# A change to a kernel

A Trainium2 kernel in raw Bass. Each change is traced through the code before it is run; then its result is given, and at the end why.

## The inputs

From the reference program:

~~~python
D_MODEL = 2048
BATCH = 1
SEQ = 128
DEPTH = 1
DEC_BATCH = 1
DEC_SEQ = 128
PAST_LEN = 128
GRID_W = 64
GLA_W = D_MODEL // 2
CONV_W = D_MODEL - GLA_W
GLA_HEADS = 4
DV_HEAD = GLA_W // GLA_HEADS
DK_HEAD = DV_HEAD // 2
GLA_DK = GLA_HEADS * DK_HEAD
GATE_RANK = 16
GATE_TAU = 16.0
CHUNK = 64
CONV_K = 31
N_EXPERTS = 16
N_GROUPS = 4
EXPERTS_PER_GROUP = N_EXPERTS // N_GROUPS
TOP_K = 2
MOE_FF = D_MODEL // 2
EXPERT_BLOCK = 128
DEEPNORM_ALPHA = (2 * DEPTH) ** 0.25
DEEPNORM_BETA = (8 * DEPTH) ** -0.25
EPS = 1e-5
V_START = 2 * GLA_DK
V_END = V_START + GLA_W
SPLIT_POINTS = (GLA_DK, 2 * GLA_DK, V_END, V_END + GLA_W, V_END + GLA_W + GATE_RANK, V_END + GLA_W + 2 * GATE_RANK)
IN_COLS = SPLIT_POINTS[-1] + 2 * CONV_W
kernel_name = 'hybrid_gla_conformer_moe_diffusion_step'
~~~

The reference program's inputs, by name, type and shape:

~~~text
x_prompt: float32 [1, 128, 2048]
x_sample: float32 [1, 128, 2048]
state_gla: float32 [1, 1, 2, 4, 128, 256]
c: float32 [1, 2048]
c_ctx: float32 [2048]
w_mod: float32 [1, 2048, 12288]
b_mod: float32 [1, 12288]
w_in: float32 [1, 2048, 5152]
w_gate_up: float32 [1, 2, 16, 512]
b_gate: float32 [1, 2, 512]
gla_norm_g: float32 [1, 1024]
w_dw: float32 [1, 31, 1024]
b_dw: float32 [1, 1024]
conv_ln_g: float32 [1, 1024]
conv_ln_b: float32 [1, 1024]
w_out: float32 [1, 2048, 2048]
ln1_g: float32 [1, 2048]
ln1_b: float32 [1, 2048]
ln2_g: float32 [1, 2048]
ln2_b: float32 [1, 2048]
w_router: float32 [2048, 16]
b_router: float32 [16]
w_e_gate: float32 [1, 16, 2048, 1024]
w_e_up: float32 [1, 16, 2048, 1024]
w_e_down: float32 [1, 16, 1024, 2048]
~~~

## The kernel

This version passes the check below. Parts that the changes do not touch are left out, as marked.

~~~python
from contextlib import ExitStack
import concourse.bass as bass
from concourse import mybir
ALU = mybir.AluOpType
ACT = mybir.ActivationFunctionType
F32 = mybir.dt.float32
I32 = mybir.dt.int32
U32 = mybir.dt.uint32
AX = mybir.AxisListType
P = 128
G = 2
D = 2048
KT = D // P
BANK = 512
NQ = D // BANK
HEADS, DK, DV = 4, 128, 256
HALF = 64
CAP = 128
BLK = 32
NBLK = CAP // BLK
GLA_W = CONV_W = 1024
CC = CONV_W // P
TAPS, PAD = 31, 15
RANK = 16
NE, NGRP, PER = 16, 4, 4
FF = 1024
FT = FF // P
EPS = 1e-5
ALPHA = 2.0 ** 0.25
TAU = 16.0
QSCALE = DK ** -0.5
SLOTS = 8
UNIT = 2048
SEG_UNITS = KT
PASS_UNITS = 8
PASSES_IN = 5
PASS_COL = (4128, 3104, 0, 1024, 2048)
Z_COL = 3072
GATE_BANKS = {1: (1, 2), 0: (2, 3)}
U_BANKS = (5, 6, 0, 5)
BACK_BANKS = ((6, 0), (1, 6))
H2T_BANKS = (0, 1, 2, 7)
STEP_UNITS = 24
PRE_UNITS = 6 * SEG_UNITS + (PASSES_IN + 2) * PASS_UNITS
MAX_EXTRA = G * P * 2 // (CAP + 1)
NSTEP = NE + MAX_EXTRA
C_ID, C_INCF, C_RESTF, C_INCB, C_RESTB, C_BEFORE, C_ONES, C_IOTA, C_SEL = [P * i for i in range(9)]
C_SUM = C_SEL + 8 * P
C_KEY = C_SUM + 2
C_J = C_KEY + 32
C_EXP = C_J + 16 * MAX_EXTRA
C_OFF = C_EXP + NSTEP + 1
C_END = C_OFF + NSTEP + 1
def hybrid_step(nc, x_prompt, x_sample, state_gla, c, c_ctx, w_mod, b_mod, w_in, w_gate_up, b_gate,
# ... lines 55 to 57 left out
    with ExitStack() as ctx:
        def sb(name, shape, dt=F32):
            return ctx.enter_context(nc.sbuf_tensor(name, shape, dt))
        def sem(name):
            return ctx.enter_context(nc.semaphore(name))
        ps = [ctx.enter_context(nc.psum_tensor(f"bank{i}", [P, BANK], F32)) for i in range(8)]
# ... lines 64 to 66 left out
        arena = sb("arena", [P, 5 * 2048])
        work = sb("work", [P, 10720])
        const = sb("const", [P, C_END])
# ... lines 70 to 81 left out
        rt = sb("rt", [P, 14, 32])
        extra = sb("extra", [P, 10, NE * MAX_EXTRA])
        steps = sb("steps", [P, 5, NSTEP + 1], I32)
        def part(t, at, *dims):
            n = 1
            for d in dims:
                n *= d
            v = t[:, at:at + n]
            if len(dims) == 2:
                return v.rearrange("p (a b) -> p a b", a=dims[0])
            if len(dims) == 3:
                return v.rearrange("p (a b c) -> p a b c", a=dims[0], b=dims[1])
            return v
# ... lines 95 to 108 left out
        acc = part(arena, 4096, G, D)
# ... lines 110 to 112 left out
        wselT = part(arena, 8448, G, P)
# ... lines 114 to 123 left out
        UW = P + 2 * PAD
# ... lines 125 to 130 left out
        XT = part(work, 0, KT, CAP)
        ye = part(work, 2048, NBLK, BANK)
# ... lines 133 to 136 left out
        yf = part(hT[:, :, :].rearrange("p k t -> p (k t)"), 0, D)
# ... lines 138 to 143 left out
        before = const[:, C_BEFORE:C_BEFORE + P]
        ones = const[:, C_ONES:C_ONES + P]
        iota = const[:, C_IOTA:C_IOTA + P]
        pick = lambda g, q: const[:, C_SEL + (2 * q + g) * P:C_SEL + (2 * q + g + 1) * P]
        key4 = const[:, C_KEY:C_KEY + 32]
        slot = [sem(f"slot{i}") for i in range(SLOTS)]
        used = sem("weights_used")
# ... lines 151 to 172 left out
        g1_in, mod2_in, row2 = [sem(n) for n in ("g1_broadcast", "ln1_mod_broadcast", "ln1_mod_rows")]
        m_ev, ln_v, ln_s, xn_rdy, h2_rdy, h2T_ps, h2T_v, h2T_s, lg_ps = [sem(n) for n in (
            "m_evacuated", "ln1_var", "ln1_sd", "x_normed", "h2_ready", "h2T_ps", "h2T_dve", "h2T_act", "logits_ps")]
        lmax, lexp, sel_rdy, rk_ps, tab_rdy = [sem(n) for n in (
            "logit_max", "logit_exp", "selected", "rank_ps", "steps_ready")]
        dch, ach = sem("dve_chain"), sem("act_chain")
        st_onehot, st_sel, st_gath, st_wTp, st_wN, st_wT, st_xv = [sem(n) for n in (
            "step_onehot", "step_weights", "step_gather_ps", "step_wT_ps", "step_wN", "step_wT", "step_x")]
        st_cmb, st_add = sem("step_combine_ps"), sem("step_added")
        bk_hs, bk_h, bk_hTp, bk_hT, bk_y, bk_yf = [sem(n) for n in (
            "block_silu", "block_h", "block_hT_ps", "block_hT", "block_y", "block_y_by_slot")]
        x1_rdy, added, g2_ps, g2_ev, t_g2f, t_base, t_mul, t_var, t_sd, t_nrm, t_gain, out_s = [sem(n) for n in (
# ... lines 185 to 189 left out
        def pass_bank(p, i):
            return (4 * p + i) % 7
        def pass_end(p):
            return 2 * SEG_UNITS + PASS_UNITS + 2 * PASS_UNITS * p - (1 if p else 0)
        def seg_slice(q):
            return slice(32 * q, 32 * q + 32)
        def for_steps(eng, expert, blocks, full):
            eng.wait_ge(tab_rdy, 1)
            with eng.Fori(0, NSTEP) as t:
                go = eng.value_load(steps[0:1, 3, bass.ds(t, 1)], min_val=0, max_val=1)
                with eng.If(go > 0):
                    nb = eng.value_load(steps[0:1, 1, bass.ds(t, 1)], min_val=1, max_val=NBLK)
                    b0 = eng.value_load(steps[0:1, 2, bass.ds(t, 1)], min_val=0, max_val=NBLK * NSTEP)
                    expert(t, b0)
                    for v in range(1, NBLK + 1):
                        with eng.If(nb == v):
                            if v < NBLK:
                                blocks(t, b0, v)
                            else:
                                full(t, b0)
        block = ctx.enter_context(nc.Block())
        @block.sync
        def _(sp):
            n = 0
            def unit(dst, src):
                nonlocal n
                if n >= SLOTS:
                    sp.wait_ge(used, n - SLOTS + 1)
                sp.dma_start(dst, src).then_inc(slot[n % SLOTS], 16)
                n += 1
            def segment(s, kts=range(KT)):
                for kt in kts:
                    unit(ring[:, n % SLOTS, :], wmod2[kt * P:(kt + 1) * P, s * D:(s + 1) * D])
            def first_mod(qb):
                for s in range(2):
                    for u in range(4):
                        unit(ring[:, n % SLOTS, :].rearrange("p (i n) -> p i n", i=4),
                             wmod2[u * 512:(u + 1) * 512, s * D + qb * BANK:s * D + (qb + 1) * BANK]
                             .rearrange("(i p) n -> p i n", i=4))
            def wide_pass(w, col, us=range(PASS_UNITS), seg=None, kt0=0):
                for i, u in enumerate(us):
                    unit(ring[:, n % SLOTS, :].rearrange("p (i n) -> p i n", i=2),
                         w[u * 256:(u + 1) * 256, col:col + 1024].rearrange("(i p) n -> p i n", i=2))
                    if seg is not None:
                        segment(seg, [kt0 + i])
            first_mod(0)
# ... lines 236 to 242 left out
            wide_pass(wout2, 0)
            wide_pass(wout2, 1024)
            segment(5)
            def expert(t, e):
                for i in range(STEP_UNITS):
                    sl = i % SLOTS
                    r = i // 2
                    if i < 16:
                        w = w_e_gate if i % 2 == 0 else w_e_up
                        src = w[0, e, r * 256:(r + 1) * 256, :].rearrange("(i p) n -> p i n", i=2)
                        dst = ring[:, sl, :].rearrange("p (i n) -> p i n", i=2)
                    else:
                        src = w_e_down[0, e, (i - 16) * P:(i - 15) * P, :]
                        dst = ring[:, sl, :]
                    sp.wait_ge(used, t * STEP_UNITS + (PRE_UNITS + i - SLOTS + 1))
                    sp.dma_start(dst, src).then_inc(slot[sl], 16)
            with sp.Fori(0, NE) as e:
                expert(e, e)
            sp.wait_ge(tab_rdy, 1)
            with sp.Fori(0, MAX_EXTRA) as j:
                go = sp.value_load(steps[0:1, 3, bass.ds(j + NE, 1)], min_val=0, max_val=1)
                eo = sp.value_load(steps[0:1, 0, bass.ds(j + NE, 1)], min_val=0, max_val=NE - 1)
                with sp.If(go > 0):
                    expert(j + NE, eo)
        @block.gpsimd
        def _(pool):
            for t in (condT[:, :, :], modrow[:, :, :], lnrow[:, :, :], wgu, attnT, uT):
                nc.gpsimd.memset(t, 0.0).then_inc(s_zero, 1)
            nc.gpsimd.memset(zT, 1.0).then_inc(s_zero, 1)
            def gates(g):
                for d in range(2):
                    pool.wait_ge(gate_out, 4 * (1 - g) + 2 * d + 2)
                    nc.gpsimd.tensor_tensor(gg[:, g, d, :], gg[:, g, d, :], grelu[:, d, :], ALU.add).then_inc(gate_rdy, 1)
            def add_segment(s):
                pool.wait_ge(seg_out, s - 1)
                nc.gpsimd.tensor_tensor(modrow[:, s - 2, :], modrow[:, s - 2, :], segrow, ALU.add).then_inc(seg_add, 1)
            gates(1)
            pool.wait_ge(s_bmod, 32)
            add_segment(2)
            gates(0)
            add_segment(3)
            pool.wait_ge(xn_rdy, 2)
            pool.wait_ge(s_lnb, 32)
            for g in range(G):
                nc.gpsimd.tensor_tensor(xres[:, g, :], xres[:, g, :], lng, ALU.mult).then_inc(pch, 1)
            for g in range(G):
                pool.wait_ge(pch, g + 1)
                nc.gpsimd.tensor_tensor(xres[:, g, :], xres[:, g, :], lnb, ALU.add).then_inc(x1_rdy, 1)
            for g in range(G):
                pool.wait_ge(x1_rdy, g + 1)
                nc.gpsimd.tensor_scalar(xres[:, g, :], xres[:, g, :], ALPHA, None, ALU.mult).then_inc(pch, 1)
            pool.wait_ge(added, 1)
            for q in range(NQ):
                cs = slice(q * BANK, (q + 1) * BANK)
                pool.wait_ge(g2_ev, NQ + q + 1)
                nc.gpsimd.tensor_tensor(acc[:, 1, cs], acc[:, 1, cs], g2b[:, 1, cs], ALU.mult).then_inc(t_g2f, 1)
                pool.wait_ge(t_g2f, q + 1)
                pool.wait_ge(pch, 2 * G)
                nc.gpsimd.tensor_tensor(acc[:, 1, cs], acc[:, 1, cs], xres[:, 1, cs], ALU.add).then_inc(t_base, 1)
            pool.wait_ge(s_ln2, 32)
            pool.wait_ge(t_nrm, 1)
            nc.gpsimd.tensor_tensor(acc[:, 0, :], acc[:, 0, :], lng, ALU.mult).then_inc(t_gain, 1)
            pool.wait_ge(t_gain, 1)
            nc.gpsimd.tensor_tensor(acc[:, 0, :], acc[:, 0, :], lnb, ALU.add).then_inc(t_out[0], 1)
        @block.scalar
        def _(act):
            n = 0
            def link(ins):
                nonlocal n
                n += 1
                ins.then_inc(ach, 1)
                act.wait_ge(ach, n)
            act.dma_start(const[:, :], table).then_inc(s_const, 16)
            r128 = lambda a: a.rearrange("(k p) -> k p", p=P)
            act.dma_start(rows[0:16, :], r128(c_ctx)).then_inc(s_rows, 16)
            act.dma_start(rows[16:32, :], r128(c[0])).then_inc(s_rows, 16)
# ... lines 319 to 346 left out
            def evac(p, dst, func):
                act.wait_ge(used, pass_end(p))
                for g in range(G):
                    for hf in range(2):
                        nc.scalar.activation(dst[:, g, hf * BANK:(hf + 1) * BANK],
                                             ps[pass_bank(p, 2 * g + hf)][:, :], func).then_inc(ev[p], 1)
# ... lines 353 to 358 left out
            def gates(g, banks):
                if g == 0:
                    act.wait_ge(gate_rdy, 2)
                for d in range(2):
                    dst = gg[:, g, d, :]
                    act.wait_ge(gate_ps, 2 * (1 - g) + d + 1)
                    nc.scalar.activation(grelu[:, d, :], ps[banks[d]][:, :], ACT.Relu, scale=-1.0).then_inc(gate_out, 1)
                    link(nc.scalar.activation(dst, ps[banks[d]][:, :], ACT.Abs))
                    link(nc.scalar.activation(dst, dst, ACT.Exp, scale=-1.0))
                    nc.scalar.activation(dst, dst, ACT.Ln, bias=ones[:, 0:1]).then_inc(gate_out, 1)
            def segment_out(s):
                act.wait_ge(used, pass_end(2 * s - 2) + 1)
                if s == 3:
                    act.wait_ge(seg_add, 1)
                nc.scalar.copy(segrow, ps[7][:, :]).then_inc(seg_out, 1)
# ... lines 374 to 417 left out
            def broadcast(dst, place, signal):
                for g in range(G):
                    for q in range(NQ):
                        r = 32 * q + g
                        act.dma_start(dst[:, g, q * BANK:(q + 1) * BANK],
                                      modrow[r:r + 1, place, :].unsqueeze(1).broadcast_to([1, P, BANK])).then_inc(signal, 16)
            act.wait_ge(o_rdy, 8)
            act.wait_ge(cT_ps, 4)
# ... lines 426 to 431 left out
            for g in range(G):
                act.wait_ge(ln_v, g + 1)
                nc.scalar.activation(small[:, 40 + g:41 + g], small[:, 37 + 2 * g:38 + 2 * g], ACT.Sqrt,
                                     bias=small[:, 63:64]).then_inc(ln_s, 1)
                for b in range(2):
                    act.wait_ge(h2T_ps, 4 * g + 2 * b + 2)
                    nc.scalar.copy(hT[:, 4 * (2 * b + 1):4 * (2 * b + 2), g * P:(g + 1) * P],
                                   ps[H2T_BANKS[2 * b + 1]][:, :].rearrange("p (k t) -> p k t", k=4)).then_inc(h2T_s, 1)
            act.wait_ge(h2_rdy, 2)
            act.dma_start(lng, ln1_g[0].partition_broadcast(P)).then_inc(s_lnb, 16)
            act.dma_start(lnb, ln1_b[0].partition_broadcast(P)).then_inc(s_lnb, 16)
# ... lines 443 to 446 left out
            def expert(t, b0):
                pass
            def blocks(t, b0, v):
                act.wait_ge(used, t * STEP_UNITS + (PRE_UNITS + 16))
                for b in range(v):
                    if b >= 2:
# ... lines 453 to 455 left out
                act.wait_ge(st_wN, t + 1)
                nc.scalar.copy(wselT, wselN).then_inc(st_wT, 1)
                act.wait_ge(used, t * STEP_UNITS + (PRE_UNITS + 24))
                act.wait_ge(bk_yf, b0 * 64 + 64)
                for b in range(v):
                    nc.scalar.copy(ye[:, b, :], ps[4 + b][:, :]).then_inc(bk_y, 1)
                    act.wait_ge(bk_y, b0 + (b + 2))
                    for q in range(4):
                        act.dma_start(yf[seg_slice(b), q * BANK:(q + 1) * BANK],
                                      ye[seg_slice(q), b, :]).then_inc(bk_yf, 16)
            def full(t, b0):
                act.wait_ge(used, t * STEP_UNITS + (PRE_UNITS + 16))
                for hf in range(2):
                    if hf:
                        act.wait_ge(bk_h, b0 + 2)
                    nc.scalar.activation(hs1, ps[hf][:, :], ACT.Silu).then_inc(bk_hs, 2)
                act.wait_ge(st_cmb, t * 8 + 8)
                act.wait_ge(st_wN, t + 1)
                nc.scalar.copy(wselT, wselN).then_inc(st_wT, 1)
                act.wait_ge(used, t * STEP_UNITS + (PRE_UNITS + 24))
                for q in range(2):
                    nc.scalar.copy(yf[:, q * BANK:(q + 1) * BANK], ps[4 + q][:, :]).then_inc(bk_y, 2)
            for_steps(act, expert, blocks, full)
            act.wait_ge(x1_rdy, 2)
# ... lines 480 to 489 left out
            act.wait_ge(t_out[0], 1)
            act.dma_start(y_prompt[0], acc[:, 0, :]).then_inc(out_s, 16)
            for i in range(2):
                cs = slice(i * D // 2, (i + 1) * D // 2)
                act.wait_ge(t_out[1], i + 1)
                act.dma_start(y_sample[0, :, cs], acc[:, 1, cs]).then_inc(out_s, 16)
            act.wait_ge(out_s, 48)
        @block.tensor
        def _(pe):
# ... lines 499 to 501 left out
            def arrive():
                pe.wait_ge(slot[n % SLOTS], 16 * (n // SLOTS + 1))
# ... lines 504 to 510 left out
            last.then_inc(tap_ps, 1)
            def seg_units(bank, kts):
                nonlocal n
                for kt in kts:
                    arrive()
                    for q in range(NQ):
                        last = mm(ps[bank][seg_slice(q), :], condT[:, kt, :],
                                  ring[:, n % SLOTS, q * BANK:(q + 1) * BANK], start=(kt == 0), stop=(kt == KT - 1))
                    last.then_inc(used, 1)
                    n += 1
            def first_mod(qb):
                nonlocal n
                for s in range(2):
                    if qb:
                        pe.wait_ge(part_ev, 2 * qb - 1 + s)
                    for u in range(4):
                        arrive()
                        for i in range(4):
                            last = mm(ps[4 + s][seg_slice(i), :], condT[:, 4 * u + i, :],
                                      ring[:, n % SLOTS, i * BANK:(i + 1) * BANK], start=(u == 0), stop=(u == 3))
                        last.then_inc(used, 1)
                        n += 1
            def mod_columns(qb):
                if qb:
                    pe.wait_ge(col_rdy, qb)
                for s in range(2):
                    pe.wait_ge(part_ev, 2 * qb + s + 1)
                    for j in range(NQ):
                        c0 = 8 * s + 2 * j
                        last = mm(ps[6][:, c0:c0 + 2], modpart[:, s, j * P:(j + 1) * P], const[:, C_SUM:C_SUM + 2],
                                  start=True, stop=True)
                last.then_inc(col_ps, 1)
            def wide_pass(bank, us=range(PASS_UNITS), before=None, after=None):
                nonlocal n
                for u in us:
# ... lines 546 to 589 left out
            def gates(g, banks):
                for d in range(2):
                    mm(ps[banks[d]][:, :], zT[:, g * P:(g + 1) * P], wgu[:, d, :], start=True, stop=True).then_inc(gate_ps, 1)
            def u_transposed():
                pe.wait_ge(ev[1], 4)
                for i in range(G * CC):
                    g, cc = divmod(i, CC)
                    b = i // 4
                    if i == 12:
                        pe.wait_ge(uT_ev, 1)
                    last = tr(ps[U_BANKS[b]][:, (i % 4) * P:(i % 4 + 1) * P], uu[:, g, cc * P:(cc + 1) * P], ident)
                    if i % 4 == 3:
                        last.then_inc(uT_ps, 1)
# ... lines 603 to 646 left out
            def half_segment(k):
                seg_units(0, range(4 * k, 4 * k + 4))
            def decays(gi, g):
                if gi == 0:
# ... lines 651 to 667 left out
            def kv(g, chunk, signal):
                for d in range(2):
                    r = slice(HALF * chunk[d], HALF * chunk[d] + HALF)
                    for h in range(HEADS):
                        last = mm(ps[4 + 2 * d + h // 2][:, (h % 2) * DV:(h % 2 + 1) * DV],
                                  kdec[r, d, h * P:(h + 1) * P], vv[r, g, h * DV:(h + 1) * DV], start=True, stop=True)
                        if h % 2:
                            last.then_inc(signal, 1)
            def scores(gi, g):
                pe.wait_ge(a_rdy, 8 * (gi + 1))
                for d in range(2):
                    for h in range(HEADS):
                        last = mm(ps[2 + d][:, h * P:(h + 1) * P], kTt[:, d, h, :], qTt[:, d, h, :],
                                  start=True, stop=True)
                    last.then_inc(at_ps, 1)
                kv(g, (0, 1), kv_ps)
# ... lines 684 to 702 left out
            def conv_transposed(i):
                g = i // 2
                if i:
                    pe.wait_ge(cT_ev, 4 * i)
                for k in range(4):
                    cc = 4 * (i % 2) + k
                    last = tr(ps[1][:, k * P:(k + 1) * P], cn[:, g, cc * P:(cc + 1) * P], ident)
                last.then_inc(cT_ps, 1)
# ... lines 711 to 730 left out
                g, kt = divmod(i, 8)
                last = tr(ps[2 + i // 4][:, (i % 4) * P:(i % 4 + 1) * P], vv[:, g, kt * P:(kt + 1) * P], ident)
                if i % 4 == 3:
                    last.then_inc(yT_ps, 1)
            pe.wait_ge(yT_ev, 4)
            wide_pass([0, 1, 2, 3])
            wide_pass([4, 5, 6, 7])
            pe.wait_ge(m_ev, 4)
            seg_units(3, range(0, 8))
            for g in range(G):
                pe.wait_ge(h2_rdy, g + 1)
                for b in range(4):
                    if g:
                        pe.wait_ge((h2T_v, h2T_s)[b % 2], b // 2 + 1)
                    for i in range(4):
                        kt = 4 * b + i
                        last = tr(ps[H2T_BANKS[b]][:, i * P:(i + 1) * P], h2[:, g, kt * P:(kt + 1) * P], ident)
                    last.then_inc(h2T_ps, 1)
                seg_units(3, (range(8, 12), range(14, 16))[g])
                if g == 0:
                    pe.wait_ge(s_wr, 32)
                pe.wait_ge(h2T_v, 2 * (g + 1))
                pe.wait_ge(h2T_s, 2 * (g + 1))
                for kt in range(KT):
                    last = mm(ps[4][:, g * NE:(g + 1) * NE], hT[:, kt, g * P:(g + 1) * P], wr[:, kt, :],
                              start=(kt == 0), stop=(kt == KT - 1))
                last.then_inc(lg_ps, 1)
                if g == 0:
                    seg_units(3, range(12, 14))
            pe.wait_ge(sel_rdy, 1)
            s_g = [rt[:, 8, 0:NE], rt[:, 8, NE:2 * NE]]
            mm(ps[5][:, 0:NE], before, s_g[0], start=True, stop=True)
            mm(ps[5][:, NE:2 * NE], before, s_g[1], start=True, stop=False)
            mm(ps[5][:, NE:2 * NE], ones, s_g[0], start=False, stop=True)
            mm(ps[5][:, 32:48], ones, s_g[0], start=True, stop=False)
            last = mm(ps[5][:, 32:48], ones, s_g[1], start=False, stop=True)
            last.then_inc(rk_ps, 1)
            def unit_in(t, i):
                pe.wait_ge(slot[i % SLOTS], t * 48 + 16 * (PRE_UNITS // SLOTS + i // SLOTS + 1))
            def expert(t, b0):
                pe.wait_ge(st_onehot, t * 2 + 2)
                pe.wait_ge(st_add, t * 8 + 8)
                for kt in range(KT):
                    for g in range(G):
                        last = mm(ps[kt // 4][:, (kt % 4) * P:(kt % 4 + 1) * P],
                                  h2[:, g, kt * P:(kt + 1) * P], sel[:, g, :], start=(g == 0), stop=(g == 1))
                    if kt % 4 == 3:
                        last.then_inc(st_gath, 1)
                pe.wait_ge(st_sel, t + 1)
                pe.wait_ge(bk_y, b0 + 1)
                for g in range(G):
                    last = tr(ps[4][:, g * P:(g + 1) * P], wsel[:, g, :], ident)
                last.then_inc(st_wTp, 1)
                pe.wait_ge(st_xv, t * 4 + 4)
                pe.wait_ge(st_wN, t + 1)
            def combine(t, b0, last=False):
                pe.wait_ge(bk_yf, b0 * 64 + 64)
                pe.wait_ge(bk_y, b0 + 1)
                pe.wait_ge(st_wT, t + 1)
                for j in range(8):
                    g, q = divmod(j, 4)
                    if g and last:
                        pe.wait_ge(t_mul, q + 1)
                    elif g:
                        pe.wait_ge(st_add, t * 8 + (q + 9))
                    mm(ps[q][:, :], wselT[:, g, :], yf[:, q * BANK:(q + 1) * BANK], start=True, stop=True).then_inc(st_cmb, 1)
            def blocks(t, b0, v):
                for i in range(16):
# ... lines 799 to 846 left out
            for_steps(pe, expert, blocks, full)
            tl = pe.value_load(steps[0:1, 4, 0:1], min_val=NE, max_val=NSTEP)
            bl = pe.value_load(steps[0:1, 4, 1:2], min_val=NE, max_val=NBLK * NSTEP)
            pe.wait_ge(bk_y, bl + 1)
            for j in range(G * NQ):
                if j >= 2:
                    pe.wait_ge(g2_ev, j - 1)
                mm(ps[4 + j % 2][:, :], pick(j // NQ, j % NQ), modrow[:, 3, :], start=True, stop=True).then_inc(g2_ps, 1)
            pe.wait_ge(st_add, tl * 8 + 8)
            combine(tl, bl, last=True)
        @block.vector
        def _(dve):
            n = 0
            v = nc.vector
            def link(ins):
                nonlocal n
                n += 1
                ins.then_inc(dch, 1)
                dve.wait_ge(dch, n)
# ... lines 866 to 872 left out
            v.tensor_scalar(bcol[:, 1], ps[6][:, 72:88].rearrange("p (a c) -> p a c", a=NQ),
                            1.0, None, ALU.add).then_inc(bcol_rdy, 1)
            dve.wait_ge(bcol_rdy, 1)
            dve.wait_ge(tap_ps, 1)
            v.tensor_copy(tapT[:, :, :], ps[7][:, 0:256].rearrange("p (c k) -> p c k", c=CC)).then_inc(tap_rdy, 1)
            def parts_out(qb):
                if qb:
                    dve.wait_ge(col_ps, qb)
                for s in range(2):
                    dve.wait_ge(used, (10 * qb - 2 if qb else 0) + 4 * (s + 1))
                    v.tensor_copy(modpart[:, s, :], ps[4 + s][:, :]).then_inc(part_ev, 1)
# ... lines 884 to 893 left out
            for qb in range(NQ):
# ... lines 895 to 897 left out
                v.tensor_tensor(modcol[:, :, qb], ps[6][:, 0:16].rearrange("p (s j c) -> p s j c", s=2, j=NQ),
                                bcol[:, :, qb].unsqueeze(3).broadcast_to([P, 2, NQ, G]), ALU.add).then_inc(col_rdy, 1)
                dve.wait_ge(col_rdy, qb + 1)
                for j in range(NQ):
# ... lines 902 to 943 left out
            def gla(gi, g):
# ... lines 945 to 958 left out
                for d in range(2):
                    dve.wait_ge(at_ps, 2 * gi + d + 1)
                    v.copy_predicated(attnT[:, d], incl[d].bitcast(U32).unsqueeze(1).broadcast_to([P, HEADS, P]),
                                      ps[2 + d][:, :].rearrange("p (h t) -> p h t", h=HEADS)).then_inc(at_ev, 1)
                if g == 1:
# ... lines 964 to 981 left out
                for h in range(HEADS):
                    v.scalar_tensor_tensor(vv[:, g, h * DV:(h + 1) * DV], ps[2 + h // 2][:, (h % 2) * DV:(h % 2 + 1) * DV],
                                           small[:, 20 + 4 * g + h:21 + 4 * g + h], rs[:, g, h * DV:(h + 1) * DV],
                                           ALU.mult, ALU.mult).then_inc(o_rdy, 1)
            def segment_in(s, bank, units):
                dve.wait_ge(used, units)
                v.tensor_tensor(modrow[:, s - 2, :], ps[bank][:, :], modrow[:, s - 2, :], ALU.add).then_inc(seg_dve, 1)
            dve.wait_ge(ev[4], 4)
            gla(0, 1)
            dve.wait_ge(s_bmod, 32)
            segment_in(4, 0, pass_end(4) + 1 + SEG_UNITS)
            gla(1, 0)
            for i in range(4):
                g, b = divmod(i, 2)
                dve.wait_ge(yT_ps, i + 1)
                v.tensor_tensor(hT[:, 4 * b:4 * b + 4, g * P:(g + 1) * P],
                                ps[2 + i][:, :].rearrange("p (k t) -> p k t", k=4),
                                gcol[:, 0, 4 * b:4 * b + 4].unsqueeze(2).broadcast_to([P, 4, P]), ALU.mult).then_inc(yT_ev, 1)
            dve.wait_ge(s_ln, 64)
            dve.wait_ge(seg_dve, 1)
# ... lines 1002 to 1006 left out
            for p in range(2):
                dve.wait_ge(used, PRE_UNITS - SEG_UNITS + (p - 1) * PASS_UNITS)
                for g in range(G):
                    for hf in range(2):
                        q = 2 * p + hf
                        cs = slice(q * BANK, (q + 1) * BANK)
                        ins = v.tensor_tensor(g1b[:, g, cs], ps[4 * p + 2 * g + hf][:, :], g1b[:, g, cs], ALU.mult)
                        ins.then_inc(m_ev, 1)
                        dve.wait_ge(m_ev, 4 * p + 2 * g + hf + 1)
                        link(v.scalar_tensor_tensor(xres[:, g, cs], xres[:, g, cs], ALPHA, g1b[:, g, cs], ALU.mult, ALU.add))
                        v.bn_stats(stats[:, g, q, :], xres[:, g, cs]).then_inc(dch, 1)
                        n += 1
            dve.wait_ge(dch, n)
            for g in range(G):
                v.bn_aggr(small[:, 36 + 2 * g:38 + 2 * g], stats[:, g, :, :]).then_inc(ln_v, 1)
            for g in range(G):
                dve.wait_ge(ln_s, g + 1)
                link(v.reciprocal(small[:, 42 + g:43 + g], small[:, 40 + g:41 + g]))
                if g == 0:
                    dve.wait_ge(mod2_in, 256)
                link(v.scalar_tensor_tensor(h2[:, g, :], xres[:, g, :], small[:, 36 + 2 * g:37 + 2 * g],
                                            G2b[:, g, :], ALU.subtract, ALU.mult))
                v.scalar_tensor_tensor(h2[:, g, :], h2[:, g, :], small[:, 42 + g:43 + g], B2b[:, g, :],
                                       ALU.mult, ALU.add).then_inc(h2_rdy, 1)
                for b in range(2):
                    dve.wait_ge(h2T_ps, 4 * g + 2 * b + 1)
                    v.tensor_copy(hT[:, 8 * b:8 * b + 4, g * P:(g + 1) * P],
                                  ps[H2T_BANKS[2 * b]][:, :].rearrange("p (k t) -> p k t", k=4)).then_inc(h2T_v, 1)
            for g in range(G):
                v.tensor_scalar(xres[:, g, :], xres[:, g, :], small[:, 36 + 2 * g:37 + 2 * g],
                                small[:, 42 + g:43 + g], ALU.subtract, ALU.mult).then_inc(xn_rdy, 1)
            v.memset(acc, 0.0).then_inc(st_add, 8)
            v.memset(wselT, 0.0).then_inc(st_wT, 1)
            dve.wait_ge(h2_rdy, 2)
            v.memset(ye, 0.0).then_inc(bk_y, 1)
            segment_in(5, 3, PRE_UNITS)
            N8 = G * NGRP
            f = lambda i: rt[:, i, 0:32]
            f3 = lambda i: rt[:, i, 0:32].rearrange("p (a b) -> p a b", b=PER)
            f8 = lambda i: rt[:, 13, 8 * i:8 * i + 8]
            b4 = lambda a: a.unsqueeze(2).broadcast_to([P, a.shape[1], PER])
            bN = lambda a: a.unsqueeze(2).broadcast_to([P, G, NE])
            g16 = lambda i: rt[:, i, 0:32].rearrange("p (g e) -> p g e", g=G)
            dve.wait_ge(s_wr, 32)
            dve.wait_ge(lg_ps, 2)
            link(v.tensor_tensor(g16(0), ps[4][:, 0:32].rearrange("p (g e) -> p g e", g=G),
                                 br[:, :].unsqueeze(1).broadcast_to([P, G, NE]), ALU.add))
            link(v.tensor_reduce(small[:, 24:26], g16(0), AX.X, ALU.max))
            v.tensor_scalar(small[:, 44:46], small[:, 24:26], -1.0, None, ALU.mult).then_inc(lmax, 1)
            dve.wait_ge(lexp, 2)
            link(v.reciprocal(small[:, 54:56], small[:, 48:50]))
            link(v.tensor_tensor(g16(2), g16(1), bN(small[:, 54:56]), ALU.mult))
            def best(src, mx, key, hot):
                link(v.tensor_reduce(mx, src, AX.X, ALU.max))
                link(v.tensor_tensor(key, src, b4(mx), ALU.is_equal))
                link(v.tensor_tensor(key, key, key4[:, 0:4 * mx.shape[1]].rearrange("p (a b) -> p a b", b=PER), ALU.mult))
                link(v.tensor_reduce(f8(3)[:, 0:mx.shape[1]], key, AX.X, ALU.max))
                link(v.tensor_tensor(hot, key, b4(f8(3)[:, 0:mx.shape[1]]), ALU.is_equal))
            best(f3(2), f8(0), f3(3), f3(4))
            link(v.scalar_tensor_tensor(f(5), f(4), -4.0, f(2), ALU.mult, ALU.add))
            best(f3(5), f8(1), f3(3), f3(6))
            link(v.tensor_tensor(f8(0), f8(0), f8(1), ALU.add))
            grp = rt[:, 7, 0:8]
            best(f8(0).rearrange("p (a b) -> p a b", b=NGRP), small[:, 24:26],
                 rt[:, 3, 0:8].rearrange("p (a b) -> p a b", b=NGRP), grp.rearrange("p (a b) -> p a b", b=NGRP))
            link(v.tensor_tensor(f(4), f(4), f(6), ALU.add))
            v.tensor_tensor(f3(8), f3(4), b4(grp), ALU.mult).then_inc(sel_rdy, 1)
            dve.wait_ge(sel_rdy, 1)
            link(v.tensor_tensor(f(5), f(8), f(2), ALU.mult))
            link(v.tensor_reduce(small[:, 24:26], g16(5), AX.X, ALU.add))
            link(v.reciprocal(small[:, 26:28], small[:, 24:26]))
            link(v.tensor_tensor(g16(5), g16(5), bN(small[:, 26:28]), ALU.mult))
            dve.wait_ge(rk_ps, 1)
            link(v.scalar_tensor_tensor(f(7), ps[5][:, 0:32], 1.0, f(8), ALU.add, ALU.mult))
            link(v.tensor_scalar(f(7), f(7), -1.0, None, ALU.add))
            r20 = lambda i: extra[:, i, 0:NSTEP + 1]
            ex = lambda i: extra[:, i, :].rearrange("p (j e) -> p j e", j=MAX_EXTRA)
            exs = lambda i: extra[:, i, 0:MAX_EXTRA]
            jn = lambda a: a.unsqueeze(1).broadcast_to([P, MAX_EXTRA, NE])
            jrow = const[:, C_J:C_J + NE * MAX_EXTRA].rearrange("p (j e) -> p j e", j=MAX_EXTRA)
            cnt, ov = rt[:, 9, 0:NE], rt[:, 9, NE:2 * NE]
            link(v.tensor_copy(cnt, ps[5][:, 32:48]))
            def block_count(dst, src, base):
                link(v.tensor_scalar(dst, src, base + BLK + 0.5, 1.0, ALU.is_gt, ALU.add))
                for k in range(2, NBLK):
                    link(v.scalar_tensor_tensor(dst, src, base + k * BLK + 0.5, dst, ALU.is_gt, ALU.add))
            def prefix(a, b, width):
                sh = 1
                while sh < width:
                    link(v.tensor_copy(rt[:, b, 0:sh], rt[:, a, 0:sh]))
                    link(v.tensor_tensor(rt[:, b, sh:width], rt[:, a, sh:width], rt[:, a, 0:width - sh], ALU.add))
                    a, b, sh = b, a, 2 * sh
                return a
            link(v.memset(rt[:, 10, :], 0.0))
            block_count(rt[:, 10, 0:NE], cnt, 0.0)
            link(v.tensor_scalar(ov, cnt, CAP + 0.5, None, ALU.is_gt))
            link(v.tensor_copy(rt[:, 11, 0:NE], ov))
            cum = rt[:, prefix(11, 12, NE), 0:NE]
            link(v.tensor_tensor(ex(0), jn(cum), jrow, ALU.is_le))
            link(v.tensor_reduce(exs(1), ex(0), AX.X, ALU.add))
            link(v.tensor_tensor(ex(2), jn(iota[:, 0:NE]), exs(1).unsqueeze(2).broadcast_to([P, MAX_EXTRA, NE]),
                                 ALU.is_equal))
            link(v.tensor_tensor(ex(2), ex(2), jn(cnt), ALU.mult))
            link(v.tensor_reduce(exs(3), ex(2), AX.X, ALU.add))
            block_count(rt[:, 10, NE:NSTEP], exs(3), float(CAP))
            link(v.tensor_copy(steps[:, 1, :], rt[:, 10, 0:NSTEP + 1]))
            link(v.tensor_copy(exs(7), rt[:, 10, NE:NSTEP]))
            blocks_to = rt[:, prefix(10, 11, NSTEP), 0:NSTEP]
            link(v.memset(steps[:, 2, 0:1], 0))
            link(v.tensor_copy(steps[:, 2, 1:NSTEP + 1], blocks_to))
            link(v.tensor_copy(steps[:, 0, :], const[:, C_EXP:C_EXP + NSTEP + 1]))
            link(v.tensor_scalar(steps[:, 0, NE:NSTEP], exs(1), NE - 1.0, None, ALU.min))
            link(v.tensor_scalar(exs(5), exs(1), NE - 0.5, None, ALU.is_lt))
            link(v.tensor_reduce(extra[:, 6, 0:1], exs(5), AX.X, ALU.add))
            link(v.tensor_scalar(steps[:, 4, 0:1], extra[:, 6, 0:1], float(NE), None, ALU.add))
            link(v.tensor_tensor(exs(5), exs(5), exs(7), ALU.mult))
            link(v.tensor_reduce(extra[:, 6, 1:2], exs(5), AX.X, ALU.add))
            link(v.tensor_tensor(steps[:, 4, 1:2], extra[:, 6, 1:2], blocks_to[:, NE - 1:NE], ALU.add))
            link(v.memset(steps[:, 3, :], 1))
            v.tensor_scalar(steps[:, 3, NE:NSTEP], exs(1), NE - 0.5, None, ALU.is_lt).then_inc(tab_rdy, 1)
            dve.wait_ge(tab_rdy, 1)
            def select(t, e):
                for g in range(G):
                    v.tensor_scalar(sel[:, g, :], iota, const[:, bass.ds(t + C_OFF, 1)],
                                    rt[:, 7, bass.ds(e + g * NE, 1)], ALU.add, ALU.is_equal).then_inc(st_onehot, 1)
                dve.wait_ge(st_onehot, t * 2 + 2)
                for g in range(G):
                    last = v.tensor_scalar(wsel[:, g, :], sel[:, g, :], rt[:, 5, bass.ds(e + g * NE, 1)], None, ALU.mult)
                last.then_inc(st_sel, 1)
            def expert(t, b0):
                for i in range(4):
                    dve.wait_ge(st_gath, t * 4 + (i + 1))
                    v.tensor_copy(XT[:, 4 * i:4 * i + 4, :],
                                  ps[i][:, :].rearrange("p (k s) -> p k s", k=4)).then_inc(st_xv, 1)
                dve.wait_ge(st_wTp, t + 1)
                dve.wait_ge(st_wT, t + 1)
                v.tensor_copy(wselN, ps[4][:, 0:256].rearrange("p (g t) -> p g t", g=G)).then_inc(st_wN, 1)
                nxt = dve.value_load(steps[0:1, 0, bass.ds(t + 1, 1)], min_val=0, max_val=NE - 1)
                select(t + 1, nxt)
            def blocks(t, b0, nb):
                for b in range(nb):
                    dve.wait_ge(bk_hs, b0 + (b + 1))
                    if b >= 2:
                        dve.wait_ge(bk_hTp, b0 + (b - 1))
                    v.tensor_tensor(hh[:, b % 2, :], hs[:, b % 2, :], ps[b][:, 256:512], ALU.mult).then_inc(bk_h, 1)
                    if b >= 1:
                        hT_out(b0, b - 1)
                hT_out(b0, nb - 1)
                add(t)
            def full(t, b0):
# ... lines 1157 to 1160 left out
                    v.tensor_tensor(hh1, hs1, ps[2 + hf][:, :], ALU.mult).then_inc(bk_h, 2)
                    dve.wait_ge(bk_hTp, b0 + (2 * hf + 2))
                    v.tensor_copy(hTf[:, 4 * hf:4 * hf + 4, :],
                                  ps[4 + hf][:, :].rearrange("p (j t) -> p j t", j=4)).then_inc(bk_hT, 2)
                add(t)
                dve.wait_ge(used, t * STEP_UNITS + (PRE_UNITS + 24))
                for q in range(2, 4):
                    v.tensor_copy(yf[:, q * BANK:(q + 1) * BANK], ps[4 + q][:, :]).then_inc(bk_yf, 128)
            def add(t):
                for j in range(8):
                    g, q = divmod(j, 4)
                    cs = slice(q * BANK, (q + 1) * BANK)
                    dve.wait_ge(st_cmb, t * 8 + (j + 1))
                    v.tensor_tensor(acc[:, g, cs], ps[q][:, :], acc[:, g, cs], ALU.add).then_inc(st_add, 1)
            def hT_out(b0, b):
                dve.wait_ge(bk_hTp, b0 + (b + 1))
                v.tensor_copy(hTm[:, b], ps[4 + b][:, 0:256].rearrange("p (j t) -> p j t", j=2)).then_inc(bk_hT, 1)
            select(0, 0)
            v.memset(yf, 0.0).then_inc(bk_yf, 64)
            for_steps(dve, expert, blocks, full)
            v.memset(small[:, 62:63], 0.0).then_inc(added, 1)
            for q in range(NQ):
                cs = slice(q * BANK, (q + 1) * BANK)
                dve.wait_ge(g2_ev, q + 1)
                link(v.tensor_tensor(acc[:, 0, cs], acc[:, 0, cs], g2b[:, 0, cs], ALU.mult))
                dve.wait_ge(pch, 2 * G)
                link(v.tensor_tensor(acc[:, 0, cs], acc[:, 0, cs], xres[:, 0, cs], ALU.add))
            tl = dve.value_load(steps[0:1, 4, 0:1], min_val=NE, max_val=NSTEP)
            for g in range(G):
                for q in range(NQ):
                    j = NQ * g + q
                    cs = slice(q * BANK, (q + 1) * BANK)
                    if g:
                        dve.wait_ge(t_base, q + 1)
                    dve.wait_ge(st_cmb, tl * 8 + (j + 1))
                    v.tensor_tensor(g2b[:, g, cs], ps[q][:, :], g2b[:, g, cs], ALU.mult).then_inc(t_mul, 1)
                    dve.wait_ge(t_mul, j + 1)
                    link(v.tensor_tensor(acc[:, g, cs], g2b[:, g, cs], acc[:, g, cs], ALU.add))
                    link(v.bn_stats(stats[:, g, q, :], acc[:, g, cs]))
                v.bn_aggr(small[:, 36 + 2 * g:38 + 2 * g], stats[:, g, :, :]).then_inc(t_var, 1)
                if g == 0:
                    dve.wait_ge(t_sd, 1)
                    link(v.reciprocal(small[:, 42:43], small[:, 40:41]))
                    v.tensor_scalar(acc[:, 0, :], acc[:, 0, :], small[:, 36:37], small[:, 42:43],
                                    ALU.subtract, ALU.mult).then_inc(t_nrm, 1)
            dve.wait_ge(s_ln2, 32)
            dve.wait_ge(t_sd, 2)
            link(v.reciprocal(small[:, 43:44], small[:, 41:42]))
            for i in range(2):
                cs = slice(i * D // 2, (i + 1) * D // 2)
                link(v.scalar_tensor_tensor(acc[:, 1, cs], acc[:, 1, cs], small[:, 38:39], lng[:, cs], ALU.subtract, ALU.mult))
                v.scalar_tensor_tensor(acc[:, 1, cs], acc[:, 1, cs], small[:, 43:44], lnb[:, cs],
                                       ALU.mult, ALU.add).then_inc(t_out[1], 1)
_INS = ['x_prompt', 'x_sample', 'state_gla', 'c', 'c_ctx', 'w_mod', 'b_mod', 'w_in', 'w_gate_up', 'b_gate',
        'gla_norm_g', 'w_dw', 'b_dw', 'conv_ln_g', 'conv_ln_b', 'w_out', 'ln1_g', 'ln1_b', 'ln2_g', 'ln2_b',
        'w_router', 'b_router', 'w_e_gate', 'w_e_up', 'w_e_down']
_OUTS = [((1, 128, 2048), 'float32'), ((1, 128, 2048), 'float32'), ((1, 1, 2, 4, 128, 256), 'float32')]
def _constants():
    import numpy as np
    t = np.zeros((P, C_END), np.float32)
    s, m = np.arange(P)[:, None], np.arange(P)[None, :]
    same = s // HALF == m // HALF
    t[:, C_ID:C_ID + P] = s == m
# ... lines 1224 to 1234 left out
    t[:, C_KEY:C_KEY + 32] = np.tile([4, 3, 2, 1], 8)
    t[:, C_J:C_J + NE * MAX_EXTRA] = np.repeat(np.arange(MAX_EXTRA), NE)
    t[:, C_EXP:C_OFF] = np.minimum(np.arange(NSTEP + 1), NE - 1)
    t[:, C_OFF:C_END] = CAP * (np.arange(NSTEP + 1) >= NE)
    nf = D // 4
    omega = np.float32(1.0) / np.power(np.float32(10000.0), np.arange(nf, dtype=np.float32) / np.float32(nf))
    tok = np.arange(P)
    pr = (tok // 64).astype(np.float32)[:, None] * omega
    pc = (tok % 64).astype(np.float32)[:, None] * omega
    pos = np.concatenate([np.sin(pr), np.cos(pr), np.sin(pc), np.cos(pc)], axis=-1).astype(np.float32)
    return t, pos
def kernel(**inputs):
# ... lines 1247 to 1253 left out
    for name, a in [(n, inputs[n]) for n in _INS] + [("table", table), ("pos", pos)]:
        a = _np.ascontiguousarray(a)
        arrays[f"in_{name}_dram"] = a
        args.append(nc.dram_tensor(f"in_{name}_dram", a.shape, _mybir.dt.from_np(a.dtype), kind="ExternalInput").ap())
    for i, (shape, dtype) in enumerate(_OUTS):
        dt = _mybir.dt.from_np(_np.dtype(dtype))
        args.append(nc.dram_tensor(f"out_{i}_dram", shape, dt, kind="ExternalOutput").ap())
# ... lines 1261 to 1264 left out
~~~

## The check

Each version is built for the chip and then run in the instruction-level simulator with its race detector on. The run must end, and the outputs must be finite and agree with the reference within bounds. A version can fail by a data race, a semaphore race, a deadlock, NaN or inf, wrong values, a read of memory that it has not written, or a refusal by the build. The simulator fills memory that was never written with NaN and refuses most reads of bytes that still belong to an earlier tile.

## Change 1, to the kernel above

~~~diff
--- before.py
+++ after.py
@@ -258,7 +258,7 @@
                     sp.dma_start(dst, src).then_inc(slot[sl], 16)
             with sp.Fori(0, NE) as e:
                 expert(e, e)
-            sp.wait_ge(tab_rdy, 1)
+            sp.wait_ge(tab_rdy, 2)
             with sp.Fori(0, MAX_EXTRA) as j:
                 go = sp.value_load(steps[0:1, 3, bass.ds(j + NE, 1)], min_val=0, max_val=1)
                 eo = sp.value_load(steps[0:1, 0, bass.ds(j + NE, 1)], min_val=0, max_val=NE - 1)
@@ -281,6 +281,13 @@
             add_segment(2)
             gates(0)
             add_segment(3)
+            pool.wait_ge(ln_v, 2)
+            nc.gpsimd.memset(acc, 0.0).then_inc(st_add, 8)
+            nc.gpsimd.memset(wselT, 0.0).then_inc(st_wT, 1)
+            pool.wait_ge(h2_rdy, 2)
+            nc.gpsimd.memset(ye, 0.0).then_inc(bk_y, 1)
+            pool.wait_ge(lg_ps, 2)
+            nc.gpsimd.memset(yf, 0.0).then_inc(bk_yf, 64)
             pool.wait_ge(xn_rdy, 2)
             pool.wait_ge(s_lnb, 32)
             for g in range(G):
@@ -746,7 +753,7 @@
                         kt = 4 * b + i
                         last = tr(ps[H2T_BANKS[b]][:, i * P:(i + 1) * P], h2[:, g, kt * P:(kt + 1) * P], ident)
                     last.then_inc(h2T_ps, 1)
-                seg_units(3, (range(8, 12), range(14, 16))[g])
+                seg_units(3, (range(8, 10), range(10, 11))[g])
                 if g == 0:
                     pe.wait_ge(s_wr, 32)
                 pe.wait_ge(h2T_v, 2 * (g + 1))
@@ -755,8 +762,7 @@
                     last = mm(ps[4][:, g * NE:(g + 1) * NE], hT[:, kt, g * P:(g + 1) * P], wr[:, kt, :],
                               start=(kt == 0), stop=(kt == KT - 1))
                 last.then_inc(lg_ps, 1)
-                if g == 0:
-                    seg_units(3, range(12, 14))
+            seg_units(3, range(11, 16))
             pe.wait_ge(sel_rdy, 1)
             s_g = [rt[:, 8, 0:NE], rt[:, 8, NE:2 * NE]]
             mm(ps[5][:, 0:NE], before, s_g[0], start=True, stop=True)
@@ -1035,11 +1041,9 @@
             for g in range(G):
                 v.tensor_scalar(xres[:, g, :], xres[:, g, :], small[:, 36 + 2 * g:37 + 2 * g],
                                 small[:, 42 + g:43 + g], ALU.subtract, ALU.mult).then_inc(xn_rdy, 1)
-            v.memset(acc, 0.0).then_inc(st_add, 8)
-            v.memset(wselT, 0.0).then_inc(st_wT, 1)
-            dve.wait_ge(h2_rdy, 2)
-            v.memset(ye, 0.0).then_inc(bk_y, 1)
-            segment_in(5, 3, PRE_UNITS)
+            link(v.memset(steps[:, 2, 0:1], 0))
+            link(v.memset(steps[:, 3, 0:NE], 1))
+            link(v.tensor_copy(steps[:, 0, :], const[:, C_EXP:C_EXP + NSTEP + 1]))
             N8 = G * NGRP
             f = lambda i: rt[:, i, 0:32]
             f3 = lambda i: rt[:, i, 0:32].rearrange("p (a b) -> p a b", b=PER)
@@ -1076,10 +1080,10 @@
             link(v.tensor_reduce(small[:, 24:26], g16(5), AX.X, ALU.add))
             link(v.reciprocal(small[:, 26:28], small[:, 24:26]))
             link(v.tensor_tensor(g16(5), g16(5), bN(small[:, 26:28]), ALU.mult))
+            segment_in(5, 3, PRE_UNITS)
             dve.wait_ge(rk_ps, 1)
             link(v.scalar_tensor_tensor(f(7), ps[5][:, 0:32], 1.0, f(8), ALU.add, ALU.mult))
             link(v.tensor_scalar(f(7), f(7), -1.0, None, ALU.add))
-            r20 = lambda i: extra[:, i, 0:NSTEP + 1]
             ex = lambda i: extra[:, i, :].rearrange("p (j e) -> p j e", j=MAX_EXTRA)
             exs = lambda i: extra[:, i, 0:MAX_EXTRA]
             jn = lambda a: a.unsqueeze(1).broadcast_to([P, MAX_EXTRA, NE])
@@ -1097,34 +1101,35 @@
                     link(v.tensor_tensor(rt[:, b, sh:width], rt[:, a, sh:width], rt[:, a, 0:width - sh], ALU.add))
                     a, b, sh = b, a, 2 * sh
                 return a
-            link(v.memset(rt[:, 10, :], 0.0))
             block_count(rt[:, 10, 0:NE], cnt, 0.0)
-            link(v.tensor_scalar(ov, cnt, CAP + 0.5, None, ALU.is_gt))
-            link(v.tensor_copy(rt[:, 11, 0:NE], ov))
-            cum = rt[:, prefix(11, 12, NE), 0:NE]
-            link(v.tensor_tensor(ex(0), jn(cum), jrow, ALU.is_le))
-            link(v.tensor_reduce(exs(1), ex(0), AX.X, ALU.add))
-            link(v.tensor_tensor(ex(2), jn(iota[:, 0:NE]), exs(1).unsqueeze(2).broadcast_to([P, MAX_EXTRA, NE]),
-                                 ALU.is_equal))
-            link(v.tensor_tensor(ex(2), ex(2), jn(cnt), ALU.mult))
-            link(v.tensor_reduce(exs(3), ex(2), AX.X, ALU.add))
-            block_count(rt[:, 10, NE:NSTEP], exs(3), float(CAP))
-            link(v.tensor_copy(steps[:, 1, :], rt[:, 10, 0:NSTEP + 1]))
-            link(v.tensor_copy(exs(7), rt[:, 10, NE:NSTEP]))
-            blocks_to = rt[:, prefix(10, 11, NSTEP), 0:NSTEP]
-            link(v.memset(steps[:, 2, 0:1], 0))
-            link(v.tensor_copy(steps[:, 2, 1:NSTEP + 1], blocks_to))
-            link(v.tensor_copy(steps[:, 0, :], const[:, C_EXP:C_EXP + NSTEP + 1]))
-            link(v.tensor_scalar(steps[:, 0, NE:NSTEP], exs(1), NE - 1.0, None, ALU.min))
-            link(v.tensor_scalar(exs(5), exs(1), NE - 0.5, None, ALU.is_lt))
-            link(v.tensor_reduce(extra[:, 6, 0:1], exs(5), AX.X, ALU.add))
-            link(v.tensor_scalar(steps[:, 4, 0:1], extra[:, 6, 0:1], float(NE), None, ALU.add))
-            link(v.tensor_tensor(exs(5), exs(5), exs(7), ALU.mult))
-            link(v.tensor_reduce(extra[:, 6, 1:2], exs(5), AX.X, ALU.add))
-            link(v.tensor_tensor(steps[:, 4, 1:2], extra[:, 6, 1:2], blocks_to[:, NE - 1:NE], ALU.add))
-            link(v.memset(steps[:, 3, :], 1))
-            v.tensor_scalar(steps[:, 3, NE:NSTEP], exs(1), NE - 0.5, None, ALU.is_lt).then_inc(tab_rdy, 1)
-            dve.wait_ge(tab_rdy, 1)
+            link(v.tensor_copy(steps[:, 1, 0:NE], rt[:, 10, 0:NE]))
+            v.tensor_copy(steps[:, 2, 1:NE + 1], rt[:, prefix(10, 11, NE), 0:NE]).then_inc(tab_rdy, 1)
+            def extra_steps():
+                link(v.tensor_scalar(ov, cnt, CAP + 0.5, None, ALU.is_gt))
+                link(v.tensor_copy(rt[:, 11, 0:NE], ov))
+                cum = rt[:, prefix(11, 12, NE), 0:NE]
+                link(v.tensor_tensor(ex(0), jn(cum), jrow, ALU.is_le))
+                link(v.tensor_reduce(exs(1), ex(0), AX.X, ALU.add))
+                link(v.tensor_tensor(ex(2), jn(iota[:, 0:NE]), exs(1).unsqueeze(2).broadcast_to([P, MAX_EXTRA, NE]),
+                                     ALU.is_equal))
+                link(v.tensor_tensor(ex(2), ex(2), jn(cnt), ALU.mult))
+                link(v.tensor_reduce(exs(3), ex(2), AX.X, ALU.add))
+                link(v.memset(rt[:, 10, :], 0.0))
+                link(v.tensor_copy(rt[:, 10, 0:NE], steps[:, 1, 0:NE]))
+                block_count(rt[:, 10, NE:NSTEP], exs(3), float(CAP))
+                link(v.tensor_copy(steps[:, 1, NE:NSTEP], rt[:, 10, NE:NSTEP]))
+                link(v.tensor_copy(exs(7), rt[:, 10, NE:NSTEP]))
+                blocks_to = rt[:, prefix(10, 11, NSTEP), 0:NSTEP]
+                link(v.tensor_copy(steps[:, 2, NE + 1:NSTEP + 1], blocks_to[:, NE:NSTEP]))
+                link(v.tensor_scalar(steps[:, 0, NE:NSTEP], exs(1), NE - 1.0, None, ALU.min))
+                link(v.tensor_scalar(steps[:, 3, NE:NSTEP], exs(1), NE - 0.5, None, ALU.is_lt))
+                link(v.tensor_scalar(exs(5), exs(1), NE - 0.5, None, ALU.is_lt))
+                link(v.tensor_reduce(extra[:, 6, 0:1], exs(5), AX.X, ALU.add))
+                link(v.tensor_scalar(steps[:, 4, 0:1], extra[:, 6, 0:1], float(NE), None, ALU.add))
+                link(v.tensor_tensor(exs(5), exs(5), exs(7), ALU.mult))
+                link(v.tensor_reduce(extra[:, 6, 1:2], exs(5), AX.X, ALU.add))
+                v.tensor_tensor(steps[:, 4, 1:2], extra[:, 6, 1:2], blocks_to[:, NE - 1:NE], ALU.add).then_inc(tab_rdy, 1)
+                dve.wait_ge(tab_rdy, 2)
             def select(t, e):
                 for g in range(G):
                     v.tensor_scalar(sel[:, g, :], iota, const[:, bass.ds(t + C_OFF, 1)],
@@ -1176,7 +1181,7 @@
                 dve.wait_ge(bk_hTp, b0 + (b + 1))
                 v.tensor_copy(hTm[:, b], ps[4 + b][:, 0:256].rearrange("p (j t) -> p j t", j=2)).then_inc(bk_hT, 1)
             select(0, 0)
-            v.memset(yf, 0.0).then_inc(bk_yf, 64)
+            extra_steps()
             for_steps(dve, expert, blocks, full)
             v.memset(small[:, 62:63], 0.0).then_inc(added, 1)
             for q in range(NQ):
~~~

### Trace

1. The diff, hunk by hunk.
 - SP: the wait before the `MAX_EXTRA` loop goes from `tab_rdy` 1 to 2.
 - Pool: four memsets are added after `add_segment(3)`: `acc` (`st_add` +8) and `wselT` (`st_wT` +1) after `ln_v` 2, `ye` (`bk_y` +1) after `h2_rdy` 2, `yf` (`bk_yf` +64) after `lg_ps` 2.
 - PE: segment 5 into bank 3 is regrouped as 8-9, 10, then 11-15 after both logits.
 - DVE: the memsets leave, three early writes to `steps` appear, and `segment_in(5, 3, PRE_UNITS)` moves down to just before `rk_ps`.
 - DVE: the table is split. Entries for 16 experts come first, with `tab_rdy` 1. `extra_steps()` runs after `select(0, 0)`, with `tab_rdy` 2. `r20` is dropped.

2. Table sizes. `MAX_EXTRA` = 512 // 129 = 3 and `NSTEP` = 19, so `steps` has 20 columns.
 - Row 0: all 20 columns come from `C_EXP`; 16-18 are rewritten later.
 - Row 1: 0-15, then 16-18.
 - Row 2: 0, then 1-16, then 17-19.
 - Row 3: 0-15, then 16-18.
 - Row 4: columns 0 and 1.
 
 Column 19 of rows 1 and 3 is no longer written. `for_steps` reads rows 1-3 at t = 0..18, and `nxt` reads row 0 at t+1, up to 19, which is written. No printed read reaches the dropped cells.

3. Values. `prefix(10, 11, NE)` has shifts 1, 2, 4, 8, so the result lands in row 10 and the raw counts there are destroyed. Are they needed again? `link(v.tensor_copy(steps[:, 1, 0:NE], rt[:, 10, 0:NE]))` saves them first, and `extra_steps` restores them after its memset. The later `prefix(10, 11, NSTEP)` has five shifts and ends in row 11. `cum` (four shifts from row 11) also ends in row 11, and is consumed by `ex(0)` before that. `blocks_to[:, NE:NSTEP]` is three values into columns 17-19, the same positions as before. `blocks_to[:, NE - 1:NE]` still gives the total for 16 experts. The numbers agree with the old table.

4. Can PE or ACT read an extra entry before it is written? Both enter at `tab_rdy` 1.
 - At t = 0 they load column 0 of rows 3, 1 and 2. All three are written by linked instructions before the increment.
 - PE then needs `st_wN` t+1 in `expert`; ACT needs `st_wN` t+1 in `blocks` and `full`. DVE signals that only inside its own `for_steps`, after `dve.wait_ge(tab_rdy, 2)`.
 - Row 3 is set to 1 for the 16 experts and every expert has at least one block, so t = 0 always runs. At t = 16 the extras are therefore ordered.
 - SP waits for 2 explicitly, and its first 16 experts read no table.
 
 During t = 0, PE's load of column 0 can coincide with DVE's writes to columns 16-18 of row 3. The bytes are disjoint at run-time addresses; a detector working from the whole dynamic range would be another matter, and no printed line decides that.

5. `tab_rdy` itself: only DVE increments it, in order, 1 then 2. The `dve.wait_ge(tab_rdy, 1)` was removed. Does DVE read what that copy writes? `select(0, 0)` reads `iota`, `const`, `rt` rows 5 and 7; `extra_steps` reads `steps` row 1, which was linked. Row 10 is read by that copy and overwritten only many linked DVE instructions later. The Trainium skill states that VectorE's queue is strict FIFO and that the next op starts after the pipeline flush; here several complete ops intervene.

6. `yf`: the first 2048 floats of `hT`, meaning kt 0-7. Its readers are the logits matmuls, and `lg_ps` 2 comes on the last of them, after PE waited on `h2T_v` 4 and `h2T_s` 4. Reads and writes of the old data are closed. Could a step write `yf` before this memset? In `full(0)`, DVE first runs `add`, which waits for `st_cmb` 1..8; those come from `combine`, which starts with `pe.wait_ge(bk_yf, b0 * 64 + 64)`. ACT's `full` waits for `st_cmb` 8, and its `blocks` waits for `bk_yf` 64. The first 64 can come only from Pool, so neither a data race nor a semaphore race arises.

7. `ye`, `wselT`, `acc` against their users.
 - PE's `expert(0)` waits for `st_add` 8 and `bk_y` 1; `combine` waits for `st_wT` 1.
 - DVE's first `acc` access follows `st_cmb` 1, hence `st_add` 8. Its `st_wN` waits for `st_wT` 1.
 - ACT's first `wselT` write follows `st_cmb` 8; its first `ye` write follows `bk_yf` 64.
 
 No other incrementer of these four can act before the memset. All targets are SBUF, so Pool may write them.

8. What did the bytes hold before? The aliases of arena 4096-8191 and 8448-8703 are mostly left out. `ln_v` 2 follows `dve.wait_ge(dch, n)`, which closes the last reads of `g1b`, and inherits every earlier DVE wait, including the W_out passes. Between it and the old spot lie uses of `xres`, `h2`, `G2b`, `B2b`, `hT` and `small`. If one of these shared `acc`, Pool would race. `xres` and `h2` live beside `acc` during the experts, so they cannot share. `G2b` and `B2b` are last read before `h2_rdy` 2, the wait kept for `ye`. Their placement is not printed, so this stays an open risk.

9. Segment 5: kt 0-7, 8-9, 10, 11-15 is 16 units in unchanged order, so ring slots and `used` match. Does the moved `segment_in` deadlock? PE reaches `PRE_UNITS` before `pe.wait_ge(sel_rdy, 1)`, and DVE signals `sel_rdy` before it waits for `PRE_UNITS`. SP needs only `used`. Bank 3 is next written by the gather, which waits for `st_onehot` 2, issued after `segment_in`. Meanwhile PE writes banks 3 and 4, then 5; DVE reads bank 4 after `lg_ps` 2 while bank 3 accumulates, and these are different banks. ACT's lines around `lexp` are left out; the printed part shows no wait on a second `seg_dve`.

10. Pool's new waits: `ln_v`, `h2_rdy` and `lg_ps` need nothing that Pool produces later; `x1_rdy` is needed only by ACT after the steps and by Pool itself. PE's experts wait for the memsets, which depend only on earlier DVE and PE work. No cycle forms.

11. `r20` has no printed use. The forecast is a pass. The riskiest new access is Pool's memset of `acc` after `ln_v` 2, closed by `dve.wait_ge(dch, n)` before `bn_aggr` so far as the old tenant is `g1b`; a data race with an unprinted alias is the main alternative.

Verdict before the run: it passes the check (chance of passing: 82 in 100).

### Result

The version passed the check.

## Why change 1 passed

A near version failed with a data race:

~~~text
RaceCondition: Single-core race (core 0)
WRITE(arena) without proper synchronization with prior op READ(arena) which is DVE instruction #392, but this WRITE is only synchronized with DVE instructions through #391.
Prior Instruction I-4957 : DVE TensorScalarPtr wait:S[m_evacuated]>=8 out=[dt.float32@xres_set+3584:[[4096, 128], [1, 512]]] in=[dt.float32@xres_set+3584:[[4096, 128], [1, 512]], 1.189207115002721, dt.float32@arena_set+7680:[[10240, 128], [1, 512]]] op0=AluOpType.mult reverse0=False op1=AluOpType.add reverse1=False apply_transpose=False is_tensor_scalar_addr=False is_scalar_tensor_tensor=True is_tensor_tensor_scan=False negate_second_output=False  update:S[dve_chain]++1
[cut]
~~~

From that version to this one:

~~~diff
--- before.py
+++ after.py
@@ -282,5 +282,5 @@
             gates(0)
             add_segment(3)
-            pool.wait_ge(m_ev, 8)
+            pool.wait_ge(ln_v, 2)
             nc.gpsimd.memset(acc, 0.0).then_inc(st_add, 8)
             nc.gpsimd.memset(wselT, 0.0).then_inc(st_wT, 1)
~~~

The riskiest new access is Pool's `nc.gpsimd.memset(acc, 0.0)`, moved onto another engine while DVE still works in the arena. `acc` is `part(arena, 4096, G, D)`, columns 4096 to 8191.

The near version waited on `m_ev` 8. Each `m_ev` increment rides on the multiply into `g1b`, and `dve.wait_ge(m_ev, ...)` then admits the `scalar_tensor_tensor` that reads the same slice. The eighth increment therefore precedes that last read. The message names it: DVE #392, waiting for `m_evacuated` >= 8 and reading arena+7680, 512 columns, the last of `acc`; the write was ordered only through #391. The printed operands match `g1b[:, 1, 1536:2048]`.

The passing line is `pool.wait_ge(ln_v, 2)`. The read is inside `link`, which waits for its `dve_chain` increment, and `dve.wait_ge(dch, n)` stands before both `bn_aggr` that raise `ln_v`. Before the change the memset was on DVE itself, after those linked reads.

The rule, from code and message: a semaphore raised by the producer of a buffer does not cover its later reader; a wait can cover that reader through an increment on the last read itself, or on a later compute instruction of the same engine, as `ln_v` is here.

On a chip. No chip run of this version is shown, and a pass in the simulator leaves that open.

The trace in hindsight. The forecast was right. Step 8 decided it: it placed `ln_v` 2 behind `dve.wait_ge(dch, n)`, the exact difference from the near version.

Step 5 is false in "the next op starts after the pipeline flush": the Trainium skill adds that a next op that is not held starts earlier. The row 10 conclusion does not depend on it, since later linked instructions intervene.

Step 8 took `g1b` as the old tenant without a printed placement; the message now supports that. The pass settles, for the simulator, step 8's open risk from `G2b` and `B2b` and step 4's dynamic-range doubt about `steps`. Step 9 rested on left-out ACT lines around `lexp`. Step 10 is false in "depend only on earlier DVE and PE work": `h2_rdy` 2 also needs ACT's `ln_s`, and `lg_ps` 2 also needs ACT's `h2T_s`; the printed ACT lines that raise them wait only on `ln_v` and `h2T_ps`, so they add no cycle.

To carry over. When a clear of a reused buffer moves to another engine, find the last read of the old tenant and check that the awaited semaphore is raised after that read, rather than by the write that fed it.
